# A change to a kernel

A Trainium2 kernel in raw Bass. Each change is traced through the code before it is run; then its result is given, and at the end why.

## The inputs

From the reference program:

~~~python
D_MODEL = 2048
BATCH = 1
SEQ = 256
DEPTH = 2
BLOCK_Q = 128
RMS_EPS = 1e-6
ROPE_THETA = 10000.0
MASK_VALUE = -1e30
DA_HEADS = 8
DA_QK_DIM = 128
DA_V_DIM = 2 * DA_QK_DIM
DA_WIDTH = DA_HEADS * DA_V_DIM
LAMBDA_STD = 0.1
SB_HEADS = 16
SB_HEAD_DIM = 128
SB_WIDTH = SB_HEADS * SB_HEAD_DIM
SEGMENT_SIZES = (
    2 * DA_HEADS * DA_QK_DIM,
    2 * DA_HEADS * DA_QK_DIM,
    DA_WIDTH,
    DA_WIDTH,
    SB_WIDTH,
    SB_WIDTH,
    SB_WIDTH,
    SB_WIDTH,
    D_MODEL,
    D_MODEL,
)
IN_COLS = sum(SEGMENT_SIZES)
N_META = 16
D_MIX = D_MODEL
CONV_W = D_MIX // 4
CONV_K = 31
HEAD_DIM = 64
N_HEADS = (D_MIX // 2) // HEAD_DIM
N_KV = 4
GROUP = N_HEADS // N_KV
ATT_W = N_HEADS * HEAD_DIM
KV_W = N_KV * HEAD_DIM
WINDOW = 128
BLOCK = 128
ROT_DIM = HEAD_DIM // 4
ROPE_THETA_2 = 500000.0
LRU_W = D_MIX // 4
LRU_HEADS = 8
LRU_HEAD_DIM = LRU_W // LRU_HEADS
LRU_CONV_K = 4
LRU_C = 8.0
IN_TOTAL = sum(IN_WIDTHS)
OUT_IN = CONV_W + ATT_W + LRU_W
LN_EPS = 1e-5
def setup_inputs(seed=0):
    out = dict(first_inputs(seed))
    for name, value in second_inputs(seed + 1).items():
        if name != "x":
            out[name + "_2"] = value
    return out
def setup_inputs(seed=0):
    import zlib
    import numpy as np
    out = dict(_drawn_inputs(seed))
    spreads = {}
    factors = {'norm_gain': 3.489,
     'qk_q_gain': 8.0,
     'qk_k_gain': 8.0,
     'lambda_k2': 7.725,
     'subln_gain': 8.0,
     'ln_in_g_2': 2.858,
     'conv_dw_b_2': 8.0,
     'conv_ln_g_2': 52.799,
     'conv_ln_b_2': 51.985,
     'conv_pw_b_2': 38.121,
     'attn_sinks_2': 45.672,
     'lru_conv_b_2': 8.0,
     'lru_ba_2': 200.0,
     'lru_bx_2': 64.0,
     'ln_in_b_2': 4.047}
    for name, (base, spread) in spreads.items():
        noise = np.random.default_rng([zlib.crc32(name.encode()), seed]).standard_normal(out[name].shape)
        drawn = base * np.exp(spread * noise) if base else spread * noise
        out[name] = __import__('jax').numpy.asarray(drawn.astype(out[name].dtype))
    for name, factor in factors.items():
        out[name] = (out[name] * factor).astype(out[name].dtype)
    return out
~~~

## The kernel

This version passes the check below. Parts that the changes do not touch are left out, as marked.

~~~python
from contextlib import ExitStack
import itertools
import math
import numpy as np
import concourse.bass as bass
from concourse import mybir
F32 = mybir.dt.float32
F32R = mybir.dt.float32r
ACT = mybir.ActivationFunctionType
ALU = mybir.AluOpType
AX = mybir.AxisListType
P = 128
DEPTH = 2
D = 2048
SEQ = 256
KC = D // P
NT = SEQ // P
HALF = 1024
RING = 4
HALVES = D * 512 // P // HALF
HEADS = 16
# ... lines 22 to 32 stand in the diff
R_COLS = R_SUBLN + 2 * P
META = 16
TOK = META + SEQ
# ... lines 36 to 42 left out
HALVES2 = HALVES * UNITS2
KEY, VAL, QUERY, CVAL, CGLU, RX, RGATE, AGATE, CGATE = 0, 2, 4, 12, 16, 20, 24, 28, 36
# ... lines 45 to 50 left out
FIRST = 6
FIRST_HALVES = FIRST * KC // 8
# ... lines 53 to 60 left out
E_MASK = E_SIN + TOK
# ... lines 62 to 105 left out
        self.at = 16512
    def place(self, name, shape, dt=F32, at=None):
        size = -(-4 * int(np.prod(shape[1:])) // 64) * 64
        offset = self.at if at is None else at
        if at is None:
            self.at += size
        return self.nc.alloc_sbuf_tensor_at(name, list(shape), dt, offset=offset)
    def psum(self, name, shape):
        return self.ctx.enter_context(self.nc.psum_tensor(name, list(shape), F32))
    def sem(self, name):
        return self.ctx.enter_context(self.nc.semaphore(name))
    def sems(self, name, n):
        return [self.sem(f"{name}{i}") for i in range(n)]
def build_program(nc, weights, x_in, consts1, params1, kept1, rope1, meta_in, ln_in, consts2, params2,
                  mats2, rows2, out):
    with ExitStack() as ctx:
        mem = Memory(nc, ctx)
        sem, sems = mem.sem, mem.sems
        raw = mem.place("raw", [P, RING, HALF])
# ... lines 125 to 127 left out
        work = mem.psum("work", [P, 4, 512])
        raw_loaded = sems("raw_loaded", RING)
        hi_ready = sem("hi_ready")
        split_ready = sem("split_ready")
# ... lines 132 to 135 left out
        hT = [mem.place(f"hT_{s}", [P, KC, SEQ], F32R) for s in ("hi", "lo")]
# ... lines 137 to 139 left out
        cst = mem.place("cst", [P, C_COLS])
        ropeC = mem.place("ropeC", [P, NT, 2, P])
        ropeS = mem.place("ropeS", [P, NT, 2, P])
        small = mem.place("small", [P, 96])
        kept = mem.place("kept", [P, DEPTH, KC + 2])
        rows_at = mem.at
# ... lines 146 to 152 stand in the diff
        TZ = mem.place("TZ", [P, NT, 256])
# ... lines 154 to 167 stand in the diff
        half_neg = small[:, 1:17]
        ssx, rstdx, half_rstdx = small[:, 20:22], small[:, 22:24], small[:, 76:78]
        lam_dot, lam_exp, neg_lam = small[:, 24:26], small[:, 26:28], small[:, 28:29]
        qk_ss, qk_rstd = small[:, 32:40], small[:, 40:48]
        neg_max, psums, precip = small[:, 48:52], small[:, 52:56], small[:, 56:60]
# ... lines 173 to 196 stand in the diff
        yT_turned, yT_hi, yT_lo, x_added = sem("yT_turned"), sem("yT_hi"), sem("yT_lo"), sem("x_added")
        mem.at = stack_base + 4 * NT * D
        F = mem.place("F", [P, KC, TOK])
        pj_at = mem.at
        PJ = mem.place("PJ", [P, 40, TOK])
# ... lines 202 to 204 left out
        mem.at = h2_at
        h2 = [mem.place(f"h2_{s}", [P, KC, TOK + 2], F32R) for s in ("hi", "lo")]
        LNT = mem.place("LNT", [P, 4, TOK])
# ... lines 208 to 217 left out
        IG = mem.place("IG", [P, 4, TOK])
# ... lines 219 to 225 left out
        mem.at = stack_base
# ... lines 227 to 263 left out
        pw_ready, pw_gated, y2_hi, y2_lo = sem("pw_ready"), sem("pw_gated"), sem("y2_hi"), sem("y2_lo")
        post_fsum, post_mean, post_shift, post_center, post_alpha, post_sq = (
            sem(n) for n in ("post_fsum", "post_mean", "post_shift", "post_center", "post_alpha", "post_sq"))
# ... lines 267 to 273 stand in the diff
            k = max(j, FROM[l])
# ... lines 275 to 297 left out
        def masking(l, c):
            parts = len(score_parts(l))
# ... lines 300 to 307 left out
        n_halves = weights.shape[0]
        def kind_of(l, i, kind):
# ... lines 310 to 321 stand in the diff
            return UNITS1 * m["l"] + step_units + (0 if this else 2)
        @block.sync
        def _(sp):
# ... lines 325 to 329 left out
            sp.dma_start(kept[:, :, :], kept1).then_inc(set_loaded, 16)
            for slot in range(RING):
                sp.dma_start(raw[:, slot, :], weights[slot]).then_inc(raw_loaded[slot], 16)
# ... lines 333 to 343 stand in the diff
            sp.wait_ge(out_stored, 8 * 16)
        @block.gpsimd
        def _(pool):
# ... lines 347 to 353 left out
            def rsqrt_mean(out_, sums, tmp, count, var_sem, value, rs_sem):
                scale(tmp, sums, 1.0 / count, RMS_EPS, ALU.mult, ALU.add).then_inc(var_sem, 1)
                pool.wait_ge(var_sem, value)
                pool.tensor_tensor(out_, tmp, half_neg[:, 0:tmp.shape[1]], ALU.pow).then_inc(rs_sem, 1)
            def layer_start(l):
# ... lines 359 to 369 left out
                scale(subln[:, :], par[:, R_SUBLN:R_SUBLN + 256], kept[:, l, KC + 1:KC + 2], None,
                                   ALU.mult).then_inc(tables_ready, 1)
                pool.wait_ge(x_ss, 2 * (l + 1))
# ... lines 373 to 391 stand in the diff
                pool.tensor_tensor(QN[:, :, :, :], QN[:, :, :, :], SQ[:, :, :, :], ALU.add).then_inc(rotating, 1)
                pool.wait_ge(rotating, 8 * m["k"] + 8)
                pool.wait_ge(qk_rs, m["k"] + 1)
                r = qk_rstd.rearrange("p (t a) -> p t a", t=NT).unsqueeze(3).to_broadcast([P, NT, 4, P])
                pool.tensor_tensor(QN[:, :, :, :], QN[:, :, :, :], r, ALU.mult).then_inc(qn_ready, 1)
            def silu_z(m):
# ... lines 398 to 401 left out
                if m["kind"] == "DA":
# ... lines 403 to 405 left out
                    pool.tensor_tensor(ZG[:, :, :], ZG[:, :, :], g, ALU.mult).then_inc(z_ready, 1)
                else:
                    pool.tensor_tensor(ZG[:, :, :], ZG[:, :, :], z, ALU.mult).then_inc(z_ready, 1)
# ... lines 409 to 421 stand in the diff
                with pool.Fori(0, 4) as j:
# ... lines 423 to 489 left out
        def _(act):
            def split(u, a, b):
                for s in range(a, b):
                    unit, slot, again = u + s // HALVES, s % RING, s % HALVES // RING
                    act.wait_ge(raw_loaded[slot], 16 * (2 * unit + again + 1))
                    if slot < RING - 1:
                        act.wait_ge(split_free[slot], 2 * unit + again)
                    elif again:
                        act.wait_ge(split_free[slot], unit + 1)
                    else:
                        act.wait_ge(acc_ready, unit)
                    act.activation(w_hi[:, slot, :], raw[:, slot, :], ACT.Copy).then_inc(hi_ready, 1)
            def split2(n):
                use, slot = HALVES * U2 + n, n % RING
# ... lines 504 to 518 left out
            def layer_start(l):
# ... lines 520 to 526 stand in the diff
                    h_hi(l, 0)
                    act.activation(w_hi[:, 0, 512:HALF], raw[:, 0, 512:HALF], ACT.Copy).then_inc(hi_ready, 1)
# ... lines 529 to 536 left out
            def first_step(m):
                l = m["l"]
                u = UNITS1 * l
                split(u, 8, 10)
                act.wait_ge(x_added, 4 * l)
                for t in range(NT):
                    act.activation(rows[:, t, :], X[:, t, :], ACT.Square, accum_out=ssx[:, t:t + 1]).then_inc(x_ss, 1)
                split(u, 10, 12)
# ... lines 545 to 555 stand in the diff
                act.wait_ge(acc_ready, u + 1)
                for t in range(NT):
                    ins = act.activation(VZ[:, t, :, :].rearrange("p a n -> p (a n)"), acc[:, 2 + t, :], ACT.Copy,
                                         scale=rstdx[:, t:t + 1])
                ins.then_inc(vz_evac, 1)
                act.wait_ge(vz_evac, m["n"] + 1)
                act.activation(TZ[:, :, :], VZ[:, :, 1, :], ACT.Tanh, scale=0.5).then_inc(z_tanh, 1)
            def evac_qk(m):
                u = first_unit(m, None)
                act.wait_ge(acc_ready, u + 1)
                for t in range(NT):
                    ins = act.activation(QK[:, t, :, :].rearrange("p a n -> p (a n)"), acc[:, t, :], ACT.Copy,
# ... lines 568 to 579 stand in the diff
                    for t, (lo, hi) in enumerate(((0, 256), (256, 384))):
                        c = 2 * t + a
                        act.activation(SM[:, a, lo:hi], SM[:, a, lo:hi], ACT.Exp, bias=neg_max[:, c:c + 1],
                                       accum_out=psums[:, c:c + 1]).then_inc(probs, 1)
# ... lines 584 to 640 stand in the diff
                for t in range(NT):
                    ins = act.activation(gate[b][:, t, :], acc[:, 2 * b + t, :], ACT.Tanh, scale=half_rstdx[:, t:t + 1])
                ins.then_inc(gate_tanh, 1)
# ... lines 644 to 654 left out
            for l in range(DEPTH):
                layer_start(l)
                layer_steps(act, l, first_step, step)
# ... lines 658 to 664 stand in the diff
                gates(l, 3)
# ... lines 666 to 946 left out
        def _(dve):
            def split(u, a, b):
                for s in range(a, b):
                    use = HALVES * u + s
                    dve.wait_ge(hi_ready, use + 1)
                    dve.tensor_tensor(w_lo[:, s % RING, :], raw[:, s % RING, :], w_hi[:, s % RING, :], ALU.subtract)\
                        .then_inc(split_ready, 1)
# ... lines 954 to 979 left out
            def first_step(m):
# ... lines 981 to 984 left out
                for a in range(2):
# ... lines 986 to 999 stand in the diff
                dve.tensor_reduce(qk_ss.rearrange("p (t a) -> p t a", t=NT), SQ[:, :, :, :], AX.X, ALU.add).then_inc(qk_sum, 1)
            def mask_scores(m):
                k = m["k"]
                dve.wait_ge(scored, m["n"] + 1)
                mask = cst[:, C_DAMASK:C_DAMASK + 384].unsqueeze(1).to_broadcast([P, 2, 384])
# ... lines 1005 to 1008 left out
            def mix_maps(m):
# ... lines 1010 to 1023 left out
            def copy_aT(m):
                dve.wait_ge(aT_turned, m["k"] + 1)
                dve.tensor_copy(AT[:, :], work[:, 0, 0:384]).then_inc(aT_copied, 1)
            def softplus(m):
# ... lines 1028 to 1084 stand in the diff
                y = rows[:, :, bass.ds(512 * j, 512)]
# ... lines 1086 to 1108 left out
            for l in range(DEPTH):
# ... lines 1110 to 1116 stand in the diff
                    gates(l, j)
# ... lines 1118 to 1618 left out
        def _(pe):
# ... lines 1620 to 1634 left out
            def halves(u, stat, a, b, parts=None, early=False):
                for s in range(a, b):
                    if parts is not None:
                        sem_, before = parts
                        pe.wait_ge(sem_, before + s + 1)
                    product(u + s // HALVES, stat, s % HALVES, s // HALVES, early)
# ... lines 1641 to 1652 left out
            def first_step(m):
                l = m["l"]
                u = UNITS1 * l
# ... lines 1656 to 1662 stand in the diff
                pe.wait_ge(qk_evac, m["n"])
# ... lines 1664 to 1670 left out
                if l == 0:
# ... lines 1672 to 1714 stand in the diff
                    pe.wait_ge(aT_copied, m["k"] + 1)
                    v = [VZ[:, t, 0, :] for t in range(NT)]
                    pe.matmul(work[:, 1, 0:256], AT[:, 256:384], v[0], start=True, stop=True)
# ... lines 1718 to 1762 stand in the diff
                halves(u, uaT, 0, 8)
# ... lines 1764 to 2072 left out
            for l in range(DEPTH):
# ... lines 2074 to 2098 left out
                for k in range(11, UNITS2):
                    for s in range(HALVES):
                        T = 4 * (k - 10) + s // 2
# ... lines 2102 to 2118 left out
def stack1_weights(w_in, w_a, w_b, w_out):
    cols, gates = stack1_columns()
    parts = [halves_of(w_in, cols)]
# ... lines 2122 to 2126 left out
    return parts
def stack1_consts():
# ... lines 2129 to 2143 stand in the diff
    inv = np.exp(-(np.arange(0, P, 2, dtype=np.float32) / np.float32(P)) * np.float32(math.log(10000.0)), dtype=np.float32)
    ang = (np.arange(SEQ, dtype=np.float32)[:, None] * inv[None, :]).astype(np.float32)
# ... lines 2146 to 2148 left out
    scale = np.array([P ** -0.5, 1.0], np.float32)
# ... lines 2150 to 2175 left out
    at = np.cumsum([0, conv, conv, conv, att, kv, kv, att, lru, lru])
# ... lines 2177 to 2186 left out
    first = w_in[:, cols[:FIRST].reshape(-1)].reshape(KC, P, FIRST, P).transpose(0, 2, 1, 3)
    first = first.reshape(FIRST_HALVES, 8, P, P).transpose(0, 2, 1, 3).reshape(FIRST_HALVES, P, HALF)
# ... lines 2189 to 2223 left out
    for at, w in ((M_WA, a["lru_wa_2"][l]), (M_WX, a["lru_wx_2"][l])):
# ... lines 2225 to 2234 left out
    weights = []
# ... lines 2236 to 2257 left out
        args.append(nc.dram_tensor(name, value.shape, mybir.dt.from_np(value.dtype), kind="ExternalInput").ap())
# ... lines 2259 to 2262 left out
~~~

## The check

Each version is built for the chip and then run in the instruction-level simulator with its race detector on. The run must end, and the outputs must be finite and agree with the reference within bounds. A version can fail by a data race, a semaphore race, a deadlock, NaN or inf, wrong values, a read of memory that it has not written, or a refusal by the build. The simulator fills memory that was never written with NaN and refuses most reads of bytes that still belong to an earlier tile.

## Change 1, to the kernel above

~~~diff
--- before.py
+++ after.py
@@ -22,11 +22,11 @@
 UNITS1 = 2 * HEADS + 16 + 4
 RMS_EPS = 1e-6
 MASK = -1e30
-C_ID, C_NEGTRI, C_NEGONE = 0, P, 2 * P
-C_DAMASK = 3 * P
-C_SBKEEP = 6 * P
-C_SBMASK = 9 * P
-C_COLS = 12 * P
+C_ID = 0
+C_DAMASK = P
+C_SBKEEP = 4 * P
+C_SBMASK = 7 * P
+C_COLS = 10 * P
 R_QK = 0
 R_LAM = R_QK + 4 * P
 R_SUBLN = R_LAM + 4 * P
@@ -146,7 +146,9 @@
         QK = mem.place("QK", [P, NT, 4, P])
         QT = mem.place("QT", [P, 4, SEQ])
         VZ = mem.place("VZ", [P, NT, 2, 256])
+        sm_at = mem.at
         SM = mem.place("SM", [P, 2, 384])
+        UB = mem.place("UB", [P, 4, 4, 32], at=sm_at)
         MX = mem.place("MX", [P, 2, 384])
         rows = mem.place("rows", [P, NT, D], at=rows_at)
         pair_at = mem.at
@@ -154,14 +156,19 @@
         ZG = mem.place("ZG", [P, NT, 256])
         yB = mem.place("yB", [P, NT, 512], at=pair_at)
         AT = mem.place("AT", [P, 384])
-        U = mem.place("U", [P, NT, 256])
+        u_at = mem.at
+        U = mem.place("U", [P, 2, NT, P])
+        UT = mem.place("UT", [P, 4, 4, 32], at=u_at)
         qn_at = mem.at
         QN = mem.place("QN", [P, NT, 4, P])
         sq_at = mem.at
         SQ = mem.place("SQ", [P, NT, 4, P])
+        QB = mem.place("QB", [P, 4, 8, 32], at=sq_at)
+        QL = mem.place("QL", [P, 4, 8, 32], at=qn_at)
+        qk_moved = nc.dram_tensor("qk_moved", (4, 32, 4, 256), F32).ap()
+        u_moved = nc.dram_tensor("u_moved", (4, 32, 4, P), F32).ap()
         gate = [mem.place("gate_a", [P, NT, 512], at=qn_at), mem.place("gate_b", [P, NT, 512], at=sq_at)]
-        sm_hi = mem.place("sm_hi", [P, 2, 384], F32R, at=qn_at)
-        sm_lo = mem.place("sm_lo", [P, 2, 384], F32R, at=sq_at)
+        CU = mem.place("CU", [P, 2, 384], at=qn_at)
         par = mem.place("par", [P, R_COLS], at=qn_at)
         assert rows_at + 16 * 1024 <= pair_at and mem.at <= 229368, mem.at
         ident = cst[:, C_ID:C_ID + P]
@@ -173,24 +180,25 @@
         o_ss, o_rstd = small[:, 60:62], small[:, 62:64]
         x_tmp, qk_tmp, o_tmp = small[:, 64:66], small[:, 66:74], small[:, 74:76]
         subln = mem.place("subln", [P, 256])
-        tri = mem.place("tri", [P, 2 * P], F32R)
         assert mem.at <= 229376, mem.at
         x_loaded = sems("x_loaded", 8)
         set_loaded, cst_loaded, par_loaded = sem("set_loaded"), sem("cst_loaded"), sem("par_loaded")
         first_hi, first_lo = sem("first_hi"), sem("first_lo")
         const_set, scale_due = sem("const_set"), sem("scale_due")
-        tables_ready, lam_dots, lam_exps, lam_ready = sem("tables_ready"), sem("lam_dots"), sem("lam_exps"), sem("lam_ready")
+        tables_ready, lam_steps = sem("tables_ready"), sem("lam_steps")
         x_ss, x_rstd = sem("x_ss"), sem("x_rstd")
         hT_turned, hT_hi, hT_lo = sem("hT_turned"), sem("hT_hi"), sem("hT_lo")
         qk_evac, qk_sq, qk_sum, rotating, qk_rs, qn_ready = (
             sem(n) for n in ("qk_evac", "qk_sq", "qk_sum", "rotating", "qk_rs", "qn_ready"))
-        qkT_turned, qkT_copied, scored = sem("qkT_turned"), sem("qkT_copied"), sem("scored")
+        qk_blocks, qk_stored, qk_loaded, qkT_copied, scored = (
+            sem(n) for n in ("qk_blocks", "qk_stored", "qk_loaded", "qkT_copied", "scored"))
         maxed, probs, mixing, mixed, aT_turned, aT_copied = (
             sem(n) for n in ("maxed", "probs", "mixing", "mixed", "aT_turned", "aT_copied"))
-        sp_steps, sp_ln, sp_sum, sp_hi, sp_ready, cumulated, w_arg, w_ready = (
-            sem(n) for n in ("sp_steps", "sp_ln", "sp_sum", "sp_hi", "sp_ready", "cumulated", "w_arg", "w_ready"))
+        sp_steps, sp_ln, sp_sum, w_turned, wT_copied, w_arg, w_ready = (
+            sem(n) for n in ("sp_steps", "sp_ln", "sp_sum", "w_turned", "wT_copied", "w_arg", "w_ready"))
         av_ready, o_sq, head_steps, o_rs, u_ready = (sem(n) for n in ("av_ready", "o_sq", "head_steps", "o_rs", "u_ready"))
-        uT_turned, uT_hi, uT_lo = sem("uT_turned"), sem("uT_hi"), sem("uT_lo")
+        u_blocks, u_stored, uT_loaded, uT_hi, uT_lo = (
+            sem("u_blocks"), sem("u_stored"), sem("uT_loaded"), sem("uT_hi"), sem("uT_lo"))
         vz_evac, z_tanh, z_half, z_ready = (sem(n) for n in ("vz_evac", "z_tanh", "z_half", "z_ready"))
         gate_tanh, gate_ready, ya_ready, yb_ready, y_ready = (
             sem(n) for n in ("gate_tanh", "gate_ready", "ya_ready", "yb_ready", "y_ready"))
@@ -267,7 +275,7 @@
         post_delta, post_ss, post_var, post_sub, post_mul = (
             sem(n) for n in ("post_delta", "post_ss", "post_var", "post_sub", "post_mul"))
         norm_root, norm_rs, post_sqsum = sem("norm_root"), sem("norm_rs"), sem("post_sqsum")
-        out_copied, out_copied2, out_stored = sem("out_copied"), sem("out_copied2"), sem("out_stored")
+        out_copied2, out_stored = sem("out_copied2"), sem("out_stored")
         def conv_tap(eng, l, ch, j):
             x, o = PJ[:, CVAL + ch, :], PJ[:, CGLU + ch, :]
             w = R2_DW + CONV_K * ch + CONV_K - 1 - j
@@ -310,12 +318,22 @@
             return {"kind": kind, "l": l, "i": i, "k": 8 * l + i, "n": HEADS * l + i + (0 if kind == "DA" else 8)}
         def layer_steps(eng, l, first, step):
             first(kind_of(l, 0, "DA"))
-            with eng.Fori(1, 8) as i:
-                step(kind_of(l, i, "DA"), kind_of(l, i - 1, "DA"))
-            step(kind_of(l, 0, "SB"), kind_of(l, 7, "DA"))
-            with eng.Fori(1, 8) as i:
-                step(kind_of(l, i, "SB"), kind_of(l, i - 1, "SB"))
-            step(None, kind_of(l, 7, "SB"))
+            step(kind_of(l, 1, "DA"), kind_of(l, 0, "DA"), None)
+            with eng.Fori(2, 8) as i:
+                step(kind_of(l, i, "DA"), kind_of(l, i - 1, "DA"), kind_of(l, i - 2, "DA"))
+            step(kind_of(l, 0, "SB"), kind_of(l, 7, "DA"), kind_of(l, 6, "DA"))
+            step(kind_of(l, 1, "SB"), kind_of(l, 0, "SB"), kind_of(l, 7, "DA"))
+            with eng.Fori(2, 8) as i:
+                step(kind_of(l, i, "SB"), kind_of(l, i - 1, "SB"), kind_of(l, i - 2, "SB"))
+            step(None, kind_of(l, 7, "SB"), kind_of(l, 6, "SB"))
+        def store_qk(eng, m):
+            eng.wait_ge(qk_blocks, m["n"] + 1)
+            eng.dma_start(qk_moved.rearrange("i c j n -> (i c) j n"), QB[:, :, :, :].rearrange("p j b r -> p j (b r)")).then_inc(qk_stored, 16)
+        def load_qk(eng, m):
+            eng.wait_ge(qk_stored, 16 * (m["n"] + 1))
+            for j in range(4):
+                eng.dma_start(QL[32 * j:32 * j + 32, :, :, :].rearrange("p i b r -> p i (b r)"),
+                              qk_moved[:, :, j, :].rearrange("i c n -> c i n")).then_inc(qk_loaded, 16)
         def first_unit(this, prev):
             m = this or prev
             step_units = 2 * m["i"] + (0 if m["kind"] == "DA" else 16)
@@ -333,11 +351,53 @@
                 x_part(slot + 1)
             for f in range(RING + 1, 8):
                 x_part(f)
-            with sp.Fori(1, n_halves // RING) as r:
-                for slot in range(RING):
-                    sp.wait_ge(split_ready, RING * r + (slot + 1 - RING))
-                    sp.dma_start(raw[:, slot, :], weights[bass.ds(RING * r + slot, 1), :, :].rearrange("a p n -> p (a n)"))\
+            def loads(first, a, b):
+                for h in range(a, b):
+                    slot = h % RING
+                    sp.wait_ge(split_ready, first + (h + 1 - RING))
+                    sp.dma_start(raw[:, slot, :], weights[bass.ds(first + h, 1), :, :].rearrange("a p n -> p (a n)"))\
                       .then_inc(raw_loaded[slot], 16)
+            def store_u(m):
+                sp.wait_ge(u_blocks, m["n"] + 1)
+                sp.dma_start(u_moved.rearrange("i c j n -> (i c) j n"), UB[:, :, :, :].rearrange("p j b r -> p j (b r)")).then_inc(u_stored, 16)
+            def load_uT(m):
+                sp.wait_ge(u_stored, 16 * (m["n"] + 1))
+                for j in range(4):
+                    sp.dma_start(UT[32 * j:32 * j + 32, :, :, :].rearrange("p i b r -> p i (b r)"),
+                                 u_moved[:, :, j, :].rearrange("i c n -> c i n")).then_inc(uT_loaded, 16)
+            def first_step(m):
+                first = HALVES * UNITS1 * m["l"]
+                loads(first, RING, 16 + RING)
+            def step(this, prev, done):
+                first = HALVES * first_unit(this, prev)
+                late = 1 if prev["kind"] == "SB" else 0
+                if late:
+                    loads(first, 4, 8)
+                else:
+                    loads(first, 4, 6)
+                    store_qk(sp, prev)
+                    loads(first, 6, 8)
+                    load_qk(sp, prev)
+                    loads(first, 8, 10)
+                if done:
+                    load_uT(done)
+                loads(first, 8 if late else 10, 16)
+                if this and this["kind"] == "SB":
+                    store_qk(sp, this)
+                loads(first, 16, 18)
+                store_u(prev)
+                loads(first, 18, 20)
+                if this and this["kind"] == "SB":
+                    load_qk(sp, this)
+            for l in range(DEPTH):
+                layer_steps(sp, l, first_step, step)
+                first = HALVES * (UNITS1 * l + 2 * HEADS + 2) + RING
+                loads(first, 0, RING)
+                load_uT(kind_of(l, 7, "SB"))
+                rest = HALVES * UNITS1 * (l + 1) + (RING if l + 1 < DEPTH else HALVES2 * DEPTH) - first
+                assert rest % RING == 0
+                with sp.Fori(1, rest // RING) as r:
+                    loads(RING * r + first, 0, RING)
             for n, (t, j) in enumerate(OUT_ORDER):
                 sp.wait_ge(out_copied2, n + 1)
                 sp.dma_start(out[t * P:t * P + P, columns_of(j)], out_rows[:, t, columns_of(j)]).then_inc(out_stored, 16)
@@ -373,19 +433,24 @@
                 rsqrt_mean(rstdx, ssx, x_tmp, D, tables_ready, 6 * (l + 1), x_rstd)
                 pool.wait_ge(x_rstd, 2 * l + 1)
                 scale(half_rstdx, rstdx, 0.5, None, ALU.mult).then_inc(x_rstd, 1)
-            def rotate(m):
+            def rotate(m, before=None):
                 pool.wait_ge(qk_evac, m["n"] + 1)
                 pool.tensor_tensor(SQ[:, :, :, :], QK[:, :, :, :], QK[:, :, :, :], ALU.mult).then_inc(qk_sq, 1)
-                pool.wait_ge(qk_sum, m["k"] + 1)
-                rsqrt_mean(qk_rstd, qk_ss, qk_tmp, P, rotating, 8 * m["k"] + 1, qk_rs)
+                if not before:
+                    pool.wait_ge(lam_steps, 4 * m["l"] + 2)
                 q4 = [QK[:, t, :, :].rearrange("p (a m) d -> p a m d", a=2) for t in range(NT)]
                 s4 = [SQ[:, t, :, :].rearrange("p (a m) d -> p a m d", a=2) for t in range(NT)]
                 n4 = [QN[:, t, :, :].rearrange("p (a m) d -> p a m d", a=2) for t in range(NT)]
                 for t in range(NT):
                     c = ropeC[:, t, :, :].unsqueeze(2).to_broadcast([P, 2, 2, P])
+                    pool.tensor_tensor(n4[t], q4[t], c, ALU.mult).then_inc(rotating, 1)
+                pool.wait_ge(qk_sum, m["k"] + 1)
+                rsqrt_mean(qk_rstd, qk_ss, qk_tmp, P, rotating, 8 * m["k"] + 3, qk_rs)
+                if before:
+                    head_norm(before)
+                for t in range(NT):
                     s = ropeS[:, t, :, :].unsqueeze(2).to_broadcast([P, 2, 2, P])
                     H = P // 2
-                    pool.tensor_tensor(n4[t], q4[t], c, ALU.mult).then_inc(rotating, 1)
                     pool.tensor_tensor(s4[t][:, :, :, 0:H], q4[t][:, :, :, H:P], s[:, :, :, 0:H], ALU.mult).then_inc(rotating, 1)
                     pool.tensor_tensor(s4[t][:, :, :, H:P], q4[t][:, :, :, 0:H], s[:, :, :, H:P], ALU.mult).then_inc(rotating, 1)
                 pool.wait_ge(rotating, 8 * m["k"] + 7)
@@ -409,13 +474,12 @@
             def head_norm(m):
                 pool.wait_ge(o_sq, 2 * (m["k"] + 1))
                 rsqrt_mean(o_rstd, o_ss, o_tmp, 256, head_steps, 2 * m["k"] + 2, o_rs)
-            def step(this, prev):
-                if prev:
-                    silu_z(prev)
-                    if prev["kind"] == "DA":
-                        head_norm(prev)
+            def step(this, prev, done):
+                silu_z(prev)
                 if this and this["kind"] == "DA":
-                    rotate(this)
+                    rotate(this, prev)
+                elif prev["kind"] == "DA":
+                    head_norm(prev)
             for l in range(DEPTH):
                 layer_start(l)
                 layer_steps(pool, l, rotate, step)
@@ -520,7 +584,7 @@
                 u = UNITS1 * l
                 if l == 0:
                     act.wait_ge(const_set, 2)
-                    act.activation(small[:, 90:91], U[:, 0, 0:1], ACT.Copy)
+                    act.activation(small[:, 90:91], U[:, 0, 0, 0:1], ACT.Copy)
                     act.wait_ge(set_loaded, 32)
                     act.wait_ge(raw_loaded[0], 16)
                     act.activation(w_hi[:, 0, 0:512], raw[:, 0, 0:512], ACT.Copy).then_inc(first_hi, 1)
@@ -545,11 +609,8 @@
                 act.wait_ge(x_rstd, 2 * l + 2)
                 evac_qk(m)
                 split(u, 12, 14)
-                act.wait_ge(lam_dots, 2 * (l + 1))
-                act.activation(lam_exp, lam_dot, ACT.Exp).then_inc(lam_exps, 1)
-                if l == 0:
-                    act.wait_ge(cst_loaded, 16)
-                    act.activation(tri[:, :], cst[:, C_NEGTRI:C_NEGTRI + 2 * P], ACT.Copy)
+                act.wait_ge(lam_steps, 4 * l + 2)
+                act.activation(lam_exp, lam_dot, ACT.Exp).then_inc(lam_steps, 1)
                 split(u, 14, 16)
             def evac_vz(m):
                 u = first_unit(m, None) + 1
@@ -568,12 +629,11 @@
                                          scale=rstdx[:, t:t + 1])
                 ins.then_inc(qk_evac, 1)
             def copy_qkT(m):
-                act.wait_ge(qkT_turned, m["n"] + 1)
-                scale = 1.0 if m["kind"] == "DA" else P ** -0.5
-                act.activation(QT[:, 0:2, :], work[:, 0, :].rearrange("p (a n) -> p a n", a=2), ACT.Copy, scale=scale)\
-                    .then_inc(qkT_copied, 1)
-                act.activation(QT[:, 2:4, :], work[:, 1, :].rearrange("p (a n) -> p a n", a=2), ACT.Copy)\
-                    .then_inc(qkT_copied, 1)
+                act.wait_ge(qk_loaded, 64 * (m["n"] + 1))
+                for a, scale in ((0, 1.0 if m["kind"] == "DA" else P ** -0.5), (2, 1.0)):
+                    act.activation(QT[:, a:a + 2, :].rearrange("p a (t i r) -> p (a t) i r", t=NT, i=4),
+                                   QL[:, :, 2 * a:2 * a + 4, :].rearrange("p i b r -> p b i r"), ACT.Copy, scale=scale)\
+                        .then_inc(qkT_copied, 1)
             def softmax(m):
                 act.wait_ge(maxed, 2 * (m["k"] + 1))
                 for a in range(2):
@@ -584,57 +644,62 @@
             def softplus(m):
                 k = m["k"]
                 act.wait_ge(scored, m["n"] + 1)
+                act.wait_ge(u_stored, 16 * m["n"])
                 act.activation(SM[:, :, :], work[:, 2:4, 0:384], ACT.Abs).then_inc(sp_steps, 1)
                 act.wait_ge(sp_steps, 2 * k + 1)
                 act.activation(SM[:, :, :], SM[:, :, :], ACT.Exp, scale=-1.0).then_inc(sp_steps, 1)
                 act.wait_ge(sp_steps, 2 * k + 2)
                 act.activation(SM[:, :, :], SM[:, :, :], ACT.Ln, bias=1.0).then_inc(sp_ln, 1)
-            def softplus_hi(m):
-                act.wait_ge(sp_sum, 2 * m["k"] + 2)
-                act.activation(sm_hi[:, :, :], SM[:, :, :], ACT.Copy).then_inc(sp_hi, 1)
             def stick_weights(m):
                 act.wait_ge(w_arg, m["k"] + 1)
                 act.activation(MX[:, :, :], MX[:, :, :], ACT.Exp).then_inc(w_ready, 1)
+            def copy_wT(m):
+                act.wait_ge(w_turned, m["k"] + 1)
+                act.activation(SM[:, :, :], work[:, 2:4, 0:384], ACT.Copy).then_inc(wT_copied, 1)
             def square_o(m):
                 act.wait_ge(av_ready, m["n"] + 1)
                 for t in range(NT):
                     act.activation(SM[:, t, 0:256], work[:, 1, 256 * t:256 * t + 256], ACT.Square,
                                    accum_out=o_ss[:, t:t + 1]).then_inc(o_sq, 1)
             def u_hi(m):
-                act.wait_ge(uT_turned, m["n"] + 1)
+                act.wait_ge(uT_loaded, 64 * (m["n"] + 1))
                 dst = (uaT if m["kind"] == "DA" else ubT)[0]
-                act.activation(dst[:, bass.ds(2 * m["i"], 2), :], work[:, 0, :].rearrange("p (c n) -> p c n", c=2), ACT.Copy)\
-                    .then_inc(uT_hi, 1)
-            def step(this, prev):
+                act.activation(dst[:, bass.ds(2 * m["i"], 2), :].rearrange("p c (t i r) -> p (c t) i r", t=NT, i=4),
+                               UT[:, :, :, :].rearrange("p i b r -> p b i r"), ACT.Copy).then_inc(uT_hi, 1)
+            def step(this, prev, done):
                 u = first_unit(this, prev)
-                if prev:
-                    split(u, 0, 4)
-                    evac_vz(prev)
+                split(u, 0, 4)
+                evac_vz(prev)
                 split(u, 4, 5)
-                if prev:
+                if prev["kind"] == "DA":
+                    split(u, 5, 8)
                     copy_qkT(prev)
-                split(u, 5, 7)
-                if prev:
-                    (softmax if prev["kind"] == "DA" else softplus)(prev)
-                split(u, 7, 8)
-                if prev and prev["kind"] == "SB":
-                    softplus_hi(prev)
-                late = prev and prev["kind"] == "SB"
-                split(u, 8, 11)
-                if late:
+                    split(u, 8, 9)
+                    if done:
+                        u_hi(done)
+                    split(u, 9, 10)
+                    softmax(prev)
+                    split(u, 10, 11)
+                    evac_qk(this)
+                    split(u, 11, 14)
+                    square_o(prev)
+                    split(u, 14, 16)
+                else:
+                    copy_qkT(prev)
+                    split(u, 5, 7)
+                    softplus(prev)
+                    split(u, 7, 9)
+                    u_hi(done)
+                    split(u, 9, 10)
                     stick_weights(prev)
-                split(u, 11, 12)
-                if this:
-                    evac_qk(this)
-                else:
-                    evac_gate(prev["l"], 0, 0)
-                if prev and prev["kind"] == "DA":
-                    square_o(prev)
-                split(u, 12, 16 if late else 15)
-                if prev:
-                    u_hi(prev)
-                if not late:
-                    split(u, 15, 16)
+                    split(u, 10, 11)
+                    copy_wT(prev)
+                    split(u, 11, 12)
+                    if this:
+                        evac_qk(this)
+                    else:
+                        evac_gate(prev["l"], 0, 0)
+                    split(u, 12, 16)
             def evac_gate(l, j, b):
                 act.wait_ge(acc_ready, UNITS1 * l + 2 * HEADS + 4 * j + b + 1)
                 act.wait_ge((ya_ready, yb_ready)[b], 4 * l + j)
@@ -658,7 +723,9 @@
                 g0 = UNITS1 * l + 2 * HEADS
                 split(g0 + 2, 0, 4)
                 evac_gate(l, 0, 1)
-                split(g0 + 2, 4, 16)
+                split(g0 + 2, 4, 6)
+                u_hi(kind_of(l, 7, "SB"))
+                split(g0 + 2, 6, 16)
                 with act.Fori(1, 3) as j:
                     gates(l, j)
                     split(g0 + 4 * j + 2, 4, 16)
@@ -986,14 +1053,14 @@
                     q = par[:, R_LAM + 2 * P * a:R_LAM + 2 * P * a + P]
                     k = par[:, R_LAM + 2 * P * a + P:R_LAM + 2 * P * (a + 1)]
                     dve.tensor_tensor_reduce(AT[:, P * a:P * a + P], q, k, 1.0, 0.0, ALU.mult, ALU.add,
-                                             lam_dot[:, a:a + 1]).then_inc(lam_dots, 1)
+                                             lam_dot[:, a:a + 1]).then_inc(lam_steps, 1)
                 split(u, 11, 12)
                 qk_sums(m)
                 split(u, 12, 15)
-                dve.wait_ge(lam_exps, l + 1)
+                dve.wait_ge(lam_steps, 4 * l + 3)
                 dve.tensor_scalar(neg_lam, lam_exp[:, 1:2], lam_exp[:, 0:1], kept[:, l, KC:KC + 1],
-                                  ALU.subtract, ALU.subtract).then_inc(lam_ready, 1)
-                dve.wait_ge(lam_ready, l + 1)
+                                  ALU.subtract, ALU.subtract).then_inc(lam_steps, 1)
+                dve.wait_ge(lam_steps, 4 * l + 4)
                 split(u, 15, 16)
             def qk_sums(m):
                 dve.wait_ge(qk_sq, m["k"] + 1)
@@ -1028,57 +1095,88 @@
                 k = m["k"]
                 dve.wait_ge(sp_ln, k + 1)
                 dve.scalar_tensor_tensor(SM[:, :, :], work[:, 2:4, 0:384], 0.0, SM[:, :, :], ALU.max, ALU.add).then_inc(sp_sum, 1)
-                dve.wait_ge(sp_sum, 2 * k + 1)
-                keep = cst[:, C_SBKEEP:C_SBKEEP + 384].unsqueeze(1).to_broadcast([P, 2, 384])
-                dve.tensor_tensor(SM[:, :, :], SM[:, :, :], keep, ALU.mult).then_inc(sp_sum, 1)
-            def softplus_lo(m):
-                dve.wait_ge(sp_hi, m["k"] + 1)
-                dve.tensor_tensor(sm_lo[:, :, :], SM[:, :, :], sm_hi[:, :, :], ALU.subtract).then_inc(sp_ready, 1)
+            def sums_after(m):
+                k = m["k"]
+                dve.wait_ge(sp_sum, 4 * k + 1)
+                keep = cst[:, C_SBKEEP:C_SBKEEP + 384]
+                for a in range(2):
+                    dve.tensor_tensor_scan(CU[:, a, ::-1], SM[:, a, ::-1], keep[:, ::-1], 0.0, ALU.add, ALU.mult).then_inc(sp_sum, 1)
             def stick_args(m):
-                dve.wait_ge(cumulated, m["k"] + 1)
+                k = m["k"]
+                dve.wait_ge(sp_sum, 4 * k + 3)
+                dve.scalar_tensor_tensor(MX[:, :, :], work[:, 2:4, 0:384], 0.0, CU[:, :, :], ALU.add, ALU.subtract).then_inc(sp_sum, 1)
+                dve.wait_ge(sp_sum, 4 * k + 4)
                 mask = cst[:, C_SBMASK:C_SBMASK + 384].unsqueeze(1).to_broadcast([P, 2, 384])
-                dve.scalar_tensor_tensor(MX[:, :, :], work[:, 2:4, 0:384], 0.0, mask, ALU.min, ALU.add).then_inc(w_arg, 1)
+                dve.scalar_tensor_tensor(MX[:, :, :], MX[:, :, :], 0.0, mask, ALU.min, ALU.add).then_inc(w_arg, 1)
             def make_u(m):
                 dve.wait_ge(z_ready, m["n"] + 1)
+                dve.wait_ge(uT_lo, m["n"])
                 if m["kind"] == "DA":
                     dve.wait_ge(o_rs, m["k"] + 1)
                     for t in range(NT):
-                        dve.scalar_tensor_tensor(U[:, t, :], work[:, 1, 256 * t:256 * t + 256], o_rstd[:, t:t + 1],
-                                                 ZG[:, t, :], ALU.mult, ALU.mult).then_inc(u_ready, 1)
+                        dve.scalar_tensor_tensor(U[:, :, t, :], work[:, 1, 256 * t:256 * t + 256].rearrange("p (c n) -> p c n", c=2),
+                                                 o_rstd[:, t:t + 1], ZG[:, t, :].rearrange("p (c n) -> p c n", c=2),
+                                                 ALU.mult, ALU.mult).then_inc(u_ready, 1)
                 else:
                     dve.wait_ge(av_ready, m["n"] + 1)
-                    dve.tensor_tensor(U[:, :, :], work[:, 1, :].rearrange("p (t n) -> p t n", t=2), ZG[:, :, :], ALU.mult)\
-                        .then_inc(u_ready, 2)
+                    for t in range(NT):
+                        dve.tensor_tensor(U[:, :, t, :], work[:, 1, 256 * t:256 * t + 256].rearrange("p (c n) -> p c n", c=2),
+                                          ZG[:, t, :].rearrange("p (c n) -> p c n", c=2), ALU.mult).then_inc(u_ready, 1)
+                dve.wait_ge(u_ready, 2 * (m["n"] + 1))
+                dve.transpose(UB[:, :, :, :].rearrange("p j b r -> p b j r"),
+                              U[:, :, :, :].rearrange("p c t (j n) -> p (c t) j n", j=4)).then_inc(u_blocks, 1)
+            def turn_qk(m):
+                if m["kind"] == "DA":
+                    dve.wait_ge(qn_ready, m["k"] + 1)
+                else:
+                    dve.wait_ge(qk_evac, m["n"] + 1)
+                src = QN if m["kind"] == "DA" else QK
+                dve.transpose(QB[:, :, :, :].rearrange("p j (a t) r -> p a t j r", a=4),
+                              src[:, :, :, :].rearrange("p t a (j n) -> p a t j n", j=4)).then_inc(qk_blocks, 1)
             def u_lo(m):
                 dve.wait_ge(uT_hi, m["n"] + 1)
                 hi, lo = uaT if m["kind"] == "DA" else ubT
                 c = bass.ds(2 * m["i"], 2)
-                dve.tensor_tensor(lo[:, c, :], work[:, 0, :].rearrange("p (c n) -> p c n", c=2), hi[:, c, :], ALU.subtract)\
-                    .then_inc(uT_lo, 1)
-            def step(this, prev):
+                tokens = "p c (t i r) -> p (c t) i r"
+                dve.tensor_tensor(lo[:, c, :].rearrange(tokens, t=NT, i=4), UT[:, :, :, :].rearrange("p i b r -> p b i r"),
+                                  hi[:, c, :].rearrange(tokens, t=NT, i=4), ALU.subtract).then_inc(uT_lo, 1)
+            def step(this, prev, done):
                 u = first_unit(this, prev)
-                split(u, 0 if prev else RING, 6)
-                if prev and prev["kind"] == "DA":
+                late = 1 if prev["kind"] == "SB" else 0
+                if late:
+                    split(u, 0, 7)
+                    softplus(prev)
+                    sums_after(prev)
+                    split(u, 7, 9)
+                    stick_args(prev)
+                    split(u, 9, 11)
+                    u_lo(done)
+                    split(u, 11, 12)
+                    if this:
+                        turn_qk(this)
+                    split(u, 12, 14)
+                    make_u(prev)
+                    split(u, 14, 16)
+                else:
+                    split(u, 0, 3)
+                    turn_qk(prev)
+                    split(u, 3, 9)
                     mask_scores(prev)
-                late = 1 if prev and prev["kind"] == "SB" else 0
-                split(u, 6, 8)
-                if prev:
-                    (softplus if late else mix_maps)(prev)
-                if late:
-                    split(u, 8, 9)
-                    softplus_lo(prev)
-                split(u, 8 + late, 10 + late)
-                if prev:
-                    (stick_args if late else copy_aT)(prev)
-                split(u, 10 + late, 12)
-                if this and this["kind"] == "DA":
-                    qk_sums(this)
-                split(u, 12, 13 + late)
-                if prev:
+                    split(u, 9, 10)
+                    if done:
+                        u_lo(done)
+                    split(u, 10, 11)
+                    mix_maps(prev)
+                    split(u, 11, 12)
+                    copy_aT(prev)
+                    if this["kind"] == "DA":
+                        qk_sums(this)
+                    split(u, 12, 13)
+                    if this["kind"] == "SB":
+                        turn_qk(this)
+                    split(u, 13, 15)
                     make_u(prev)
-                split(u, 13 + late, 16)
-                if prev:
-                    u_lo(prev)
+                    split(u, 15, 16)
             def branch(l, j, b):
                 dve.wait_ge(acc_ready, UNITS1 * l + 2 * HEADS + 4 * j + 2 + b + 1)
                 dve.wait_ge(gate_ready, 8 * l + 2 * j + b + 1)
@@ -1110,7 +1208,9 @@
                 layer_start(l)
                 layer_steps(dve, l, first_step, step)
                 g0 = UNITS1 * l + 2 * HEADS
-                split(g0 + 2, 0, 12)
+                split(g0 + 2, 0, 7)
+                u_lo(kind_of(l, 7, "SB"))
+                split(g0 + 2, 7, 12)
                 branch(l, 0, 0)
                 split(g0 + 2, 12, 16)
                 with dve.Fori(1, 3) as j:
@@ -1656,7 +1756,7 @@
                 if l == 0:
                     pe.wait_ge(const_set, 2)
                     for _ in range(FIRST_WARM):
-                        pe.matmul(work[:, 3, 0:256], U[:, 0, 0:P], U[:, 1, :], start=True, stop=True)
+                        pe.matmul(work[:, 3, 0:256], U[:, 0, 0, :], U[:, 1, :, :], start=True, stop=True)
                     pe.wait_ge(set_loaded, 32)
                     turn_h(l, 0)
                     turn_h(l, 1)
@@ -1672,43 +1772,24 @@
                     pe.wait_ge(cst_loaded, 16)
                 pe.wait_ge(vz_evac, m["n"])
                 halves(u, hT, 8, 16)
-            def turn_qk(m):
-                if m["kind"] == "DA":
-                    pe.wait_ge(qn_ready, m["k"] + 1)
-                src = QN if m["kind"] == "DA" else QK
-                pe.wait_ge(uT_lo, m["n"])
-                for a in range(4):
-                    for t in range(NT):
-                        o = a % 2 * SEQ + t * P
-                        ins = pe.transpose(work[:, a // 2, o:o + P], src[:, t, a, :], ident)
-                ins.then_inc(qkT_turned, 1)
             def scores(m):
                 pe.wait_ge(qkT_copied, 2 * (m["n"] + 1))
                 for a in range(2):
                     q, k = QT[:, a, :], QT[:, 2 + a, :]
-                    if m["kind"] == "DA":
-                        pe.matmul(work[:, 2 + a, 0:256], q[:, P:256], k, start=True, stop=True, skip_group_check=True)
-                        ins = pe.matmul(work[:, 2 + a, 256:384], q[:, 0:P], k[:, 0:P], start=False, stop=True, skip_group_check=True)
-                    else:
-                        pe.matmul(work[:, 2 + a, 0:256], k[:, 0:P], q, start=True, stop=True, skip_group_check=True)
-                        ins = pe.matmul(work[:, 2 + a, 256:384], k[:, P:256], q[:, P:256], start=False, stop=True,
-                                        skip_group_check=True)
+                    pe.matmul(work[:, 2 + a, 0:256], q[:, P:256], k, start=True, stop=True, skip_group_check=True)
+                    ins = pe.matmul(work[:, 2 + a, 256:384], q[:, 0:P], k[:, 0:P], start=False, stop=True, skip_group_check=True)
                 ins.then_inc(scored, 1)
             def turn_a(m):
                 pe.wait_ge(mixed, 2 * (m["k"] + 1))
                 for b in range(3):
                     ins = pe.transpose(work[:, 0, b * P:b * P + P], MX[:, 0, b * P:b * P + P], ident)
                 ins.then_inc(aT_turned, 1)
-            def cumulate(m):
-                pe.wait_ge(sp_ready, m["k"] + 1)
+            def turn_w(m):
+                pe.wait_ge(w_ready, m["k"] + 1)
                 for a in range(2):
-                    for part in (sm_hi, sm_lo):
-                        pe.matmul(work[:, 2 + a, 0:384], tri[:, 0:P], part[:, a, :], start=False, stop=True,
-                                  skip_group_check=True)
-                    for part in (sm_hi, sm_lo):
-                        ins = pe.matmul(work[:, 2 + a, P:256], tri[:, P:2 * P], part[:, a, 256:384], start=False,
-                                        stop=True, skip_group_check=True)
-                ins.then_inc(cumulated, 1)
+                    for b in range(3):
+                        ins = pe.transpose(work[:, 2 + a, b * P:b * P + P], MX[:, a, b * P:b * P + P], ident)
+                ins.then_inc(w_turned, 1)
             def values(m):
                 pe.wait_ge(vz_evac, m["n"] + 1)
                 if m["kind"] == "DA":
@@ -1718,45 +1799,39 @@
                     pe.matmul(work[:, 1, 256:512], AT[:, 0:P], v[0], start=True, stop=False)
                     pe.matmul(work[:, 1, 256:512], AT[:, P:256], v[1], start=False, stop=True).then_inc(av_ready, 1)
                 else:
-                    pe.wait_ge(w_ready, m["k"] + 1)
+                    pe.wait_ge(wT_copied, m["k"] + 1)
                     for a in range(2):
                         v = [VZ[:, t, 0, a * P:a * P + P] for t in range(NT)]
                         o = a * P
-                        pe.matmul(work[:, 1, o:o + P], MX[:, a, 0:P], v[0], start=True, stop=True)
-                        pe.matmul(work[:, 1, 256 + o:256 + o + P], MX[:, a, P:256], v[0], start=True, stop=False)
-                        ins = pe.matmul(work[:, 1, 256 + o:256 + o + P], MX[:, a, 256:384], v[1], start=False, stop=True)
+                        pe.matmul(work[:, 1, o:o + P], SM[:, a, 256:384], v[0], start=True, stop=True)
+                        pe.matmul(work[:, 1, 256 + o:256 + o + P], SM[:, a, 0:P], v[0], start=True, stop=False)
+                        ins = pe.matmul(work[:, 1, 256 + o:256 + o + P], SM[:, a, P:256], v[1], start=False, stop=True)
                     ins.then_inc(av_ready, 1)
-            def turn_u(m):
-                pe.wait_ge(u_ready, 2 * (m["n"] + 1))
-                for c in range(2):
-                    for t in range(NT):
-                        o = c * SEQ + t * P
-                        ins = pe.transpose(work[:, 0, o:o + P], U[:, t, c * P:c * P + P], ident)
-                ins.then_inc(uT_turned, 1)
-            def step(this, prev):
+            def step(this, prev, done):
                 u = first_unit(this, prev)
                 m = this or prev
                 pe.wait_ge(qk_evac, this["n"] if this else prev["n"] + 1)
-                parts = None if prev else (hT_lo, 8 * this["l"])
-                halves(u, hT, 0, 1, parts)
-                if prev:
-                    turn_qk(prev)
-                halves(u, hT, 1, 3, parts)
-                if prev:
+                late = prev["kind"] == "SB"
+                vz_free = this["n"] if this else prev["n"] + 1
+                if late:
+                    halves(u, hT, 0, 3)
                     scores(prev)
-                late = 1 if prev and prev["kind"] == "SB" else 0
-                halves(u, hT, 3, 7 + late, parts)
-                if prev:
-                    (cumulate if late else turn_a)(prev)
-                halves(u, hT, 7 + late, 8, parts)
-                pe.wait_ge(vz_evac, this["n"] if this else prev["n"] + 1)
-                halves(u, hT, 8, 9 + late)
-                if prev:
+                    halves(u, hT, 3, 8)
+                    pe.wait_ge(vz_evac, vz_free)
+                    turn_w(prev)
+                    halves(u, hT, 8, 10)
                     values(prev)
-                halves(u, hT, 9 + late, 13 + late)
-                if prev:
-                    turn_u(prev)
-                halves(u, hT, 13 + late, 16)
+                    halves(u, hT, 10, 16)
+                else:
+                    halves(u, hT, 0, 6)
+                    scores(prev)
+                    halves(u, hT, 6, 8)
+                    pe.wait_ge(vz_evac, vz_free)
+                    halves(u, hT, 8, 10)
+                    turn_a(prev)
+                    halves(u, hT, 10, 11)
+                    values(prev)
+                    halves(u, hT, 11, 16)
             def branches(l, j):
                 u = UNITS1 * l + 2 * HEADS + 4 * j + 2
                 pe.wait_ge(gate_tanh, 8 * l + 2 * j + 1)
@@ -2129,15 +2204,13 @@
     i = np.arange(P)
     c = np.zeros((P, C_COLS), np.float32)
     c[:, C_ID:C_ID + P] = np.eye(P)
-    c[:, C_NEGTRI:C_NEGTRI + P] = -(i[:, None] >= i[None, :]).astype(np.float32)
-    c[:, C_NEGONE:C_NEGONE + P] = -1.0
     causal = np.where(i[None, :] <= i[:, None], 0.0, MASK)
     c[:, C_DAMASK + P:C_DAMASK + 2 * P] = causal
     c[:, C_DAMASK + 2 * P:C_DAMASK + 3 * P] = causal
-    keep = (i[:, None] < i[None, :]).astype(np.float32)
+    keep = (i[None, :] < i[:, None]).astype(np.float32)
     for at, (full, diag) in ((C_SBKEEP, (1.0, keep)), (C_SBMASK, (0.0, np.where(keep > 0, 0.0, MASK)))):
-        c[:, at:at + P] = diag
-        c[:, at + P:at + 2 * P] = full
+        c[:, at:at + P] = full
+        c[:, at + P:at + 2 * P] = diag
         c[:, at + 2 * P:at + 3 * P] = diag
     return c
 def stack1_rope():
~~~

### Trace

1. Hunks in order.
 - Constants: `C_NEGTRI`/`C_NEGONE` go and the masks move down.
 - Buffers: UB aliases SM; UT aliases U; QB aliases SQ; QL and CU alias QN; DRAM `qk_moved`, `u_moved` are new; `sm_hi`, `sm_lo`, `tri` go.
 - Semaphores: `lam_steps` merges three; `qk_blocks/qk_stored/qk_loaded`, `u_blocks/u_stored/uT_loaded`, `w_turned/wT_copied` are new.
 - `layer_steps` passes `done`.
 - SP interleaves weight loads with stores and loads of moved blocks.
 - Pool moves `head_norm` into `rotate`.
 - ACT and DVE re-place their pieces; a scan replaces `cumulate`.
 - PE drops `turn_qk`, `turn_u`; adds `turn_w`.
 - Host masks are re-laid.

2. Space. CU is 2*384*4 = 3072 bytes inside QN's 4096. QB and QL are 4*8*32*4 = 4096, UB and UT 2048. `tri` frees 1024 and constants shrink, so nothing grows.

3. Weight loads. `UNITS1 = 52`, HALVES = 8. `first_step` loads halves 4..19. Step DA1 has first = 16 and loads 20..35. The last step has first = 256 and ends at 275. The tail starts at 8*34+4 = 276, loads four, and `rest` = 416+4-276 = 144, so `Fori(1, 36)` ends at 419. Layer 1 begins at 416+4 = 420. No gap or repeat.

4. Is the block transpose indexed correctly? DVE gives QB[32i+c, j, b, r] = src[32i+r, b, 32j+c]. The DRAM row is (i c), so `load_qk` gives QL[32j+c, i, b, r], feature on the partition and token 32i+r. `copy_qkT` writes (t i r) with b = (a t). That matches. U has b = (c t) and uses the same route. The 32x32 blocks are what VectorE can transpose.

5. Scan. Columns 0:256 are query tile 1, 256:384 tile 0. Reversed, tile 0 accumulates from key 127 with keep = key < query. At column 255, key 127 of the diagonal block, keep is 0 on every row, so the state resets. Columns 127..0 have keep 1 and carry on. The sum includes the key itself, as `NEGTRI` with i >= j did. `MX = work - CU`, then min 0 and mask. `turn_w` blocks 0, 1, 2 become SM 0:P, P:256, 256:384, and `values` pairs them with v0, v1, v0. The values agree.

6. Counters. `sp_sum` takes 1+2+1 = 4 per k, with waits 4k+1, 4k+3, 4k+4. `lam_steps` takes DVE 2, ACT 1, DVE 1, each after the last. `rotating`: two products plus the variance give 8k+3, four rotations give 8k+7, the add 8k+8. Each agrees.

7. Can `rotate` overwrite `par`? QN covers R_LAM, and `pool.wait_ge(lam_steps, 4 * m["l"] + 2)` follows both dot products. SQ covers R_SUBLN, read by Pool itself earlier in `layer_start`, where its wait for `tables_ready` at `6 * (l + 1)` covers that read. Later QN writes follow `qk_evac`, which ACT issues after `copy_qkT(prev)` has read QL.

8. Deadlock, middle DA step. SP loads 4,5, then waits `qk_blocks`; DVE reaches `turn_qk` after halves 0..2, already supplied. ACT's `copy_qkT` after half 7 needs `load_qk`, after loads 6,7, whose waits are four splits. PE runs 0..5 before `scores`, so ACT half 9 finds slot 1 free. `turn_a` after PE half 9 needs `mixed`, which needs ACT's softmax before half 10. `values` needs `copy_aT` after half 11, which waits only on the finished unit. `square_o` precedes ACT half 14. No cycle.

9. SB step and tail. `softplus` on DVE after half 6 follows PE's `scores` after half 2. ACT half 10 needs PE half 6; `copy_wT` then feeds `values`. In the tail ACT halves 4,5 need PE halves 0,1, and `branches` shows only `gate_tanh` before `halves(u, uaT, 0, 8)`. `ubT` starts at half 8, whose split follows `u_lo`. This closes too.

10. UT, U, DRAM reuse. `make_u` has `dve.wait_ge(uT_lo, m["n"])`, so U, UB and `u_moved` are rewritten only after the previous round trip. QB and `qk_moved` are protected through `qk_evac` after `copy_qkT`. CU is read by `stick_args` before `turn_qk` on DVE, so QL lands later.

11. UB shares SM's first 2048 bytes: who guards the store's read against the next SM write? In SB, ACT has `act.wait_ge(u_stored, 16 * m["n"])`. In DA the first SM writer is DVE's masking after `dve.wait_ge(scored, m["n"] + 1)`; the exact instruction is left out, but `softmax` uses SM in place, so SM must be filled there. `u_stored` is new, so unchanged lines cannot wait on it.

12. Follow DA2 (n = 2). `store_u` of n = 1 is issued at the end of the prior step. In this step SP issues `store_qk(n=2)`, `load_qk(n=2)`, loads 8,9, and only then `load_uT(done)`, which waits `u_stored >= 32`. DVE runs `mask_scores` after half 8 and `u_lo(done)` after half 9, so `uT_hi` comes too late. ACT's `u_hi(done)` follows `split(u, 8, 9)`, too late as well. The chain to the mask is `qk_stored`, `qk_loaded`, `qkT_copied`, `scored`; none contains a wait on `u_stored`.

13. Does the shared SP queue order it? The Trainium skill's DMA page says completion is not FIFO per issuing engine, and that the completion semaphore is the ordering an author has. It also says a later descriptor on one engine's queue finishes after the earlier one has read. Both stores have 128 partitions and spread over 16 engines, so the chip probably reads UB in time. No semaphore states this order. Whether the detector credits it is not shown.

14. PSUM: banks 2,3 are rewritten by `turn_w` after `w_ready`, past `stick_args`; the next `scores` follows `wT_copied`. Bank 1 is rewritten after `mixed` or `wT_copied`, past the old `make_u`. These close.

15. Forecast: arithmetic, counts and progress hold up. The one open place is UB's store against the DA mask's write of SM, guarded only by queue position from DA1 on. A data race is the likeliest failure; a pass remains quite possible if the detector follows queue order.

Verdict before the run: it fails with a data race (chance of passing: 50 in 100).

### Result

The version passed the check. It also gave the right result on a Trainium2 chip.

## Why change 1 passed

A near version failed with a data race:

~~~text
RaceCondition: Single-core race (core 0)
WRITE(QB_79) without proper synchronization with prior op READ(WT_83) which is PE instruction #1977, but this WRITE is only synchronized with PE instructions through #1952.
Prior Instruction I-10699 :  PE Matmult wait:S[wT_copied]>=1 out=[dt.float32@work_set+512:[[2048, 128], [1, 128]]] in=[dt.float32@VZ_66_set:[[1024, 128], [1, 128]], dt.float32@WT_83_set+256:[[768, 128], [1, 128]]] start_tensor_calc=True stop_tensor_calc=True tile_size=(128, 128) tile_position=(0, 0) 
[cut]
~~~

From that version to this one:

~~~diff
--- before.py
+++ after.py
@@ -169,5 +169,4 @@
         u_moved = nc.dram_tensor("u_moved", (4, 32, 4, P), F32).ap()
         gate = [mem.place("gate_a", [P, NT, 512], at=qn_at), mem.place("gate_b", [P, NT, 512], at=sq_at)]
-        WT = mem.place("WT", [P, 2, 384], at=sq_at)
         CU = mem.place("CU", [P, 2, 384], at=qn_at)
         par = mem.place("par", [P, R_COLS], at=qn_at)
@@ -657,5 +656,5 @@
             def copy_wT(m):
                 act.wait_ge(w_turned, m["k"] + 1)
-                act.activation(WT[:, :, :], work[:, 2:4, 0:384], ACT.Copy).then_inc(wT_copied, 1)
+                act.activation(SM[:, :, :], work[:, 2:4, 0:384], ACT.Copy).then_inc(wT_copied, 1)
             def square_o(m):
                 act.wait_ge(av_ready, m["n"] + 1)
@@ -1805,7 +1804,7 @@
                         v = [VZ[:, t, 0, a * P:a * P + P] for t in range(NT)]
                         o = a * P
-                        pe.matmul(work[:, 1, o:o + P], WT[:, a, 256:384], v[0], start=True, stop=True)
-                        pe.matmul(work[:, 1, 256 + o:256 + o + P], WT[:, a, 0:P], v[0], start=True, stop=False)
-                        ins = pe.matmul(work[:, 1, 256 + o:256 + o + P], WT[:, a, P:256], v[1], start=False, stop=True)
+                        pe.matmul(work[:, 1, o:o + P], SM[:, a, 256:384], v[0], start=True, stop=True)
+                        pe.matmul(work[:, 1, 256 + o:256 + o + P], SM[:, a, 0:P], v[0], start=True, stop=False)
+                        ins = pe.matmul(work[:, 1, 256 + o:256 + o + P], SM[:, a, P:256], v[1], start=False, stop=True)
                     ins.then_inc(av_ready, 1)
             def step(this, prev, done):
~~~

The place most easily broken is the storage for the transposed stick weights. `copy_wT` writes them and three matmuls per head half in `values` read them, late in an SB step.

The near version put them in `WT` at `sq_at`, the bytes of `QB`. In the same step DVE runs `turn_qk(this)`, which for SB waits only on `qk_evac`. ACT raises that count after `copy_wT`, which waits on `w_turned`, and after `acc_ready`, so it covers PE only through `turn_w`, which follows the unit's first eight halves. PE issues `values(prev)` after half 9. The message matches: the write of `QB_79` knows PE only through #1952, while matmul #1977, waiting on `wT_copied`, reads `WT_83`. The writer is not named beyond `QB_79`, but `QB` is new in this change and the transpose in `turn_qk` is the only line that writes it.

Here `copy_wT` writes `SM`, which `QB` does not share. The next writer of those bytes is the transpose into `UB`, inside `make_u`, whose SB branch first has `dve.wait_ge(av_ready, m["n"] + 1)`. The last matmul of `values` raises `av_ready`, and the Trainium skill's TensorE page says matmuls complete in program order. The old contents of `SM` are spent too: the scan reads them before `w_arg`, `w_ready` and `w_turned` let `copy_wT` run.

The rule is the message's: a write on one engine needs a synchronised path from another engine's earlier read of those bytes. The chip run was right as well.

The trace in hindsight. Step 13 went wrong, and the forecast in step 15, "guarded only by queue position", rests on it. Step 12 rightly finds no wait on `u_stored` before the DA mask, and step 13 then concludes "No semaphore states this order". It assumed a semaphore speaks only for its own DMA.

The Trainium skill's DMA page says the increment is a strongly ordered write that lands only after every earlier write from that SDMA engine. Both SP stores span 128 partitions, so each uses all 16 engines, and `store_qk` is issued after the earlier `store_u`. `load_qk` waits for `qk_stored` at its full count, so on every engine the `u_moved` writes have landed and `UB` has been read. `qk_loaded`, `qkT_copied` and `scored` carry that to the mask. That the detector credits exactly this path is likely; the pass does not print it.

No step visited the `SM` reads in `values` against the `UB` write in `make_u`; step 9 only says `copy_wT` "then feeds `values`". The `av_ready` wait closes it. The other counts hold.

To carry over. When a change gives a buffer's bytes a second use, find the next writer of those bytes and the wait that covers the last reader. For a DMA reader, check whether a later DMA's full count on the same queue and the same engines already covers it.
